# A change to a kernel

A Trainium2 kernel in raw Bass. Each change is traced through the code before it is run; then its result is given, and at the end why.

## The inputs

From the reference program:

~~~python
D_MODEL = 1024
BATCH = 1
SEQ = 2048
DEPTH = 1
DEC_BATCH = 8
DEC_SEQ = 1
PAST_LEN = 16384
PAGE_SIZE = 128
N_HEADS = 8
N_KV_HEADS = 2
HEAD_DIM = 64
Q_GROUP = N_HEADS // N_KV_HEADS
ATTN_DIM = N_HEADS * HEAD_DIM
KV_DIM = N_KV_HEADS * HEAD_DIM
WINDOW = 128
ATTN_BLOCK = WINDOW
ROPE_THETA = 10000.0
ATTN_SCALE = HEAD_DIM ** -0.5
CONV_CH = D_MODEL - ATTN_DIM
CONV_WIDTH = 31
MIX_DIM = ATTN_DIM + CONV_CH
IN_DIM = ATTN_DIM + 2 * KV_DIM + 2 * CONV_CH
N_GROUPS = 4
EXPERTS_PER_GROUP = 8
N_EXPERTS = N_GROUPS * EXPERTS_PER_GROUP
TOP_K_IN_GROUP = 2
D_FF_EXPERT = 256
DISPATCH_BLOCK = 128
LN_EPS = 1e-5
NEG_INF = -1e30
ALPHA = (2.0 * DEPTH) ** 0.25
BETA = (8.0 * DEPTH) ** -0.25
kernel_name = "hymba_swa_sink_conformer_hiermoe_step"
_drawn_inputs = setup_inputs
def setup_inputs(seed: int = 0) -> dict:
    key = jax.random.key(seed)
    ks = jax.random.split(key, 24)
    def nrm(k, shape, scale):
        return jax.random.normal(k, shape, jnp.float32) * scale
    col_scale = jnp.ones((IN_DIM,), jnp.float32).at[ATTN_DIM + KV_DIM:ATTN_DIM + 2 * KV_DIM].set(BETA)
    return {
        "x_prompt": nrm(ks[0], (BATCH, SEQ, D_MODEL), 1.0),
        "x_sample": nrm(ks[1], (DEC_BATCH, DEC_SEQ, D_MODEL), 1.0),
        "cache_k": nrm(ks[2], (DEPTH, DEC_BATCH, WINDOW, N_KV_HEADS, HEAD_DIM), 1.0),
        "cache_v": nrm(ks[3], (DEPTH, DEC_BATCH, WINDOW, N_KV_HEADS, HEAD_DIM), 0.5),
        "state_conv": nrm(ks[4], (DEPTH, DEC_BATCH, CONV_WIDTH - 1, CONV_CH), 0.5),
        "w_in": nrm(ks[5], (DEPTH, D_MODEL, IN_DIM), D_MODEL ** -0.5) * col_scale,
        "b_in": nrm(ks[6], (DEPTH, IN_DIM), 0.02),
        "sinks": nrm(ks[7], (DEPTH, N_HEADS), 1.0),
        "conv_w": nrm(ks[8], (DEPTH, CONV_WIDTH, CONV_CH), CONV_WIDTH ** -0.5),
        "conv_b": nrm(ks[9], (DEPTH, CONV_CH), 0.02),
        "ln_conv_g": 1.0 + nrm(ks[10], (DEPTH, CONV_CH), 0.05),
        "ln_conv_b": nrm(ks[11], (DEPTH, CONV_CH), 0.02),
        "w_out": nrm(ks[12], (DEPTH, MIX_DIM, D_MODEL), MIX_DIM ** -0.5) * BETA,
        "b_out": nrm(ks[13], (DEPTH, D_MODEL), 0.02),
        "ln1_g": 1.0 + nrm(ks[14], (DEPTH, D_MODEL), 0.05),
        "ln1_b": nrm(ks[15], (DEPTH, D_MODEL), 0.02),
        "w_router_group": nrm(ks[16], (DEPTH, D_MODEL, N_GROUPS), D_MODEL ** -0.5),
        "w_router_expert": nrm(ks[17], (DEPTH, D_MODEL, N_GROUPS, EXPERTS_PER_GROUP), D_MODEL ** -0.5),
        "w1": nrm(ks[18], (DEPTH, N_EXPERTS, D_MODEL, D_FF_EXPERT), D_MODEL ** -0.5),
        "w3": nrm(ks[19], (DEPTH, N_EXPERTS, D_MODEL, D_FF_EXPERT), D_MODEL ** -0.5),
        "w2": nrm(ks[20], (DEPTH, N_EXPERTS, D_FF_EXPERT, D_MODEL), D_FF_EXPERT ** -0.5) * BETA,
        "ln2_g": 1.0 + nrm(ks[21], (DEPTH, D_MODEL), 0.05),
        "ln2_b": nrm(ks[22], (DEPTH, D_MODEL), 0.02),
    }
def setup_inputs(seed=0):
    import zlib
    import numpy as np
    out = dict(_drawn_inputs(seed))
    spreads = {}
    factors = {'sinks': 59.807,
     'conv_b': 4.322,
     'ln_conv_g': 3.164,
     'ln_conv_b': 7.161,
     'ln2_b': 2.834,
     'b_out': 3.217}
    for name, (base, spread) in spreads.items():
        noise = np.random.default_rng([zlib.crc32(name.encode()), seed]).standard_normal(out[name].shape)
        drawn = base * np.exp(spread * noise) if base else spread * noise
        out[name] = __import__('jax').numpy.asarray(drawn.astype(out[name].dtype))
    for name, factor in factors.items():
        out[name] = (out[name] * factor).astype(out[name].dtype)
    return out
~~~

## The kernel

This version passes the check below. Parts that the changes do not touch are left out, as marked.

~~~python
from contextlib import ExitStack
import numpy as np
import concourse.bass as bass
from concourse import mybir
F32 = mybir.dt.float32
I32 = mybir.dt.int32
U32 = mybir.dt.uint32
ALU = mybir.AluOpType
ACT = mybir.ActivationFunctionType
AX = mybir.AxisListType.X
P = 128
D = 1024
SEQ = 2048
DEC = 8
HEADS, KVH, HD = 8, 2, 64
# ... lines 16 to 23 left out
NG, EPG = 4, 8
NE = NG * EPG
FF = 256
# ... lines 27 to 32 left out
KD = D // P
CC = CH // P
NT = SEQ // P
TOK = SEQ + DEC
PAIRS = 2 * TOK
U = P // 2
NU = (PAIRS + NE * U - 2) // U
NB = -(-NU // 2)
RING = 3
WR = 4
WCOLS = 2 * KD * FF + 2 * D
# ... lines 44 to 46 left out
MAXC = -(-TOK // P)
NBT = 2 * NB
assert NBT <= P
UN = 6
CAP = MAXC * P
# ... lines 52 to 123 left out
def after(eng, sem, tile, per=1):
    if isinstance(tile, int) and tile < 0:
        return
    eng.wait_ge(sem, (tile + 1) * per)
# ... lines 128 to 139 left out
def layer(nc, a, o, scratch):
    with ExitStack() as ctx:
        s = {n: ctx.enter_context(nc.semaphore(n)) for n in SEMS}
        def sb(name, cols, dt=F32, rows=P):
            return ctx.enter_context(nc.sbuf_tensor(name, [rows, cols], dt))
# ... lines 145 to 147 left out
        h_dram, acc_dram, slots_dram, u_dram, conv_dram, at_dram = scratch
# ... lines 149 to 155 left out
        wmem = big[:, 8192:32768]
        assert WR * WCOLS <= 32768 - 8192
        w_up = view(big[:, 0:2 * KD * FF], m=2, k=KD, f=FF).rearrange("p m k f -> p k m f")
# ... lines 159 to 164 left out
        ln_g, ln_b, bx = (lnx[:, D * i:D * (i + 1)] for i in range(3))
# ... lines 166 to 170 left out
        counts = sb("counts", NE)
        slot_v = [sb(f"slot_v{i}", 4) for i in range(2)]
        slot_i = [sb(f"slot_i{i}", 2, I32) for i in range(2)]
# ... lines 174 to 178 left out
        def take(cols):
            at = used[0]
# ... lines 181 to 223 left out
        NROW = DEC * (TAPS - 1) // 2
# ... lines 225 to 229 left out
        lst, lmv, lrs, lve = sm[:, 72:84], sm[:, 84:86], sm[:, 86:87], sm[:, 87:88]
# ... lines 231 to 233 left out
        e2s = [sm[:, 126:128], sm[:, 128:130]]
        g2s, r2s = sm[:, 130:132], sm[:, 132:134]
        route = sb("route", 5 * NE)
        le, ohs, rk, ttr_out = (route[:, NE * i:NE * (i + 1)] for i in range(4))
        oh1 = [sm[:, 134:134 + NE], sm[:, 166:166 + NE]]
        oh2 = [sm[:, 198:198 + NE], route[:, 4 * NE:5 * NE]]
# ... lines 240 to 243 left out
        M0 = ctx.enter_context(nc.psum_tensor("M0", [P, 512], F32))
# ... lines 245 to 257 left out
        tab = view(sb("tab", 2 * UN)[:, :], j=UN, w=2)
# ... lines 259 to 262 left out
        nblk_i = sb("nblk_i", 1, I32)
# ... lines 264 to 266 left out
        block_i = sb("block_i", 3 * NBT + 4 * UN, I32)
# ... lines 268 to 279 left out
        OUT_IN = [NT] + list(range(NT))
# ... lines 281 to 285 left out
        def rows_of(tile):
            return DEC if tile == NT else P
        def set_bank(half, i):
            at = (i % KVH) * 4 * P + (i // KVH) * 2 * P
            return (bank_S, bank_T)[half][:, at:at + 2 * P]
        def rows_at(tile, side):
            at = side * HD if tile == NT else 0
# ... lines 293 to 299 left out
        def _(sp):
# ... lines 301 to 307 left out
            def load_w_conv(piece, k0, k1):
                src = a["w_conv"].rearrange("p (k n) -> p k n", k=KD)[:, k0:k1, :]
                sp.dma_start(w_conv[:, k0:k1, :], src).then_inc(s[f"wc_in{piece}"], 16)
# ... lines 311 to 330 left out
            sp.dma_start(slots_dram, a["slots"]).then_inc(s["slots_in"], 16)
# ... lines 332 to 335 left out
            for src, dst in (("cache_k", "new_k_sample"), ("cache_v", "new_v_sample")):
                sp.dma_start(o[dst][:, 0:WIN - 1, :], a[src][:, 1:WIN, :]).then_inc(s["s_kc"], 16)
# ... lines 338 to 355 left out
            def load_matrix(i, q, m):
                e, at = i * WR + q, q * WCOLS + 2 * D * m
                k = 2 if m == 2 else KD
                if not isinstance(e, int):
                    sp.wait_ge(s["eids_ok"], 1)
                if not isinstance(e, int) or e:
                    sp.wait_ge(s[f"w{m}_ld"], e * 16)
                src = a[("w1", "w3", "w2")[m]][bass.ds(q * EPG + i, 1)].rearrange("e (p k) n -> (e p) (k n)", k=k)
                sp.dma_start(wmem[:, at:at + 2 * D], src).then_inc(s[f"w{m}_ld"], 16)
# ... lines 365 to 384 left out
            def load_x(c):
                tile = OUT_IN[c]
                after(sp, s["o1_ev"], c - 2)
                if tile == NT:
                    for half in range(2):
                        cols = slice(512 * half, 512 * (half + 1))
# ... lines 391 to 393 left out
            def store_h(c):
                tile = OUT_IN[c]
                n = rows_of(tile)
                after(sp, s["h_ok"], c)
                sp.dma_start(h_dram[P * tile:P * tile + n, :], r[c % 2][0:n, :]).then_inc(s[f"h_out{c % 2}"], 16)
                sp.dma_start(acc_dram[P * tile:P * tile + n, :], r[c % 2][0:n, :]).then_inc(s[f"h_out{c % 2}"], 16)
            for step in range(STEPS):
# ... lines 401 to 424 left out
                if step == 3:
                    sp.dma_start(ln_g, a["ln1_g"].partition_broadcast(P)).then_inc(s["ln1_in"], 16)
                    sp.wait_ge(s["pe_sB"], 1)
                    sp.dma_start(ln_b, a["ln1_b"].partition_broadcast(P)).then_inc(s["ln1_in"], 16)
                if CHUNKS - 1 in CHUNK_OF[step]:
                    sp.wait_ge(s["cv_ev"], CHUNKS)
                    dst = conv_dram.rearrange("(w i) (c h p) -> c h i w p", i=32, c=2, h=2)
                    for part, (lo, hi) in enumerate(((0, 16), (16, WINS))):
                        for h in range(2):
                            for c in range(2):
                                at = h * 64 + c * 32
                                sp.dma_start(dst[c, h][:, lo:hi, :], conv_sb[at:at + 32, lo:hi, :]).then_inc(s[f"cvd_st{part}"], 16)
                        if part == 0:
# ... lines 438 to 459 left out
                if c + 2 <= NT:
                    if c >= 1:
                        load_attn(c + 2)
                    load_x(c + 2)
                if 1 <= c <= 3 * (WR - 1):
                    if c == 4:
                        sp.wait_ge(s["cvd_st1"], 64)
                    load_matrix(0, 1 + (c - 1) // 3, (c - 1) % 3)
# ... lines 468 to 474 stand in the diff
                sp.wait_ge(s["eids_ok"], 1)
                sp.wait_ge(s["pe_dn"], done)
                load(i, q)
            with sp.Fori(1, NE // WR) as i:
                for q in range(WR):
                    replace(i, q)
            sp.wait_ge(s["y_out"], 16 * n_blocks)
            for t in range(NT + 1):
                n = rows_of(t)
                sp.dma_start(out_t[0:n, t], acc_dram[t * P:t * P + n, :]).then_inc(s[f"c_in{group_of(t)}"], 16)
            for t in range(NT + 1):
                n = rows_of(t)
# ... lines 487 to 493 left out
        def _(pe):
            mm, tr = nc.tensor.matmul, nc.tensor.transpose
            def conv_in(i):
                lhs, n = xT_of(i), rows_of(CONV_IN[i])
# ... lines 498 to 507 left out
            def project_in(dst, load, c0, c1, sem):
                lhs, n = xT_of(load), rows_of(LOADS[load])
# ... lines 510 to 532 left out
            def flip(bank, sm_h, sem):
                for i in range(4):
                    for w in range(2):
                        at = (2 * i + w) * P
                        last = tr(bank[:, at:at + P], sm_h[:, i, w * P:(w + 1) * P], ident)
                last.then_inc(sem, 1)
            def values(t, half, pt):
                pt4 = pt.rearrange("p (g kv) w t -> p g kv w t", kv=KVH)
                for w in range(2):
                    key_tile = t if w == t % 2 else t - 1
                    for kv in range(KVH):
                        last = mm(M0[kv * HD:(kv + 1) * HD, half * 2 * P:(half + 1) * 2 * P],
# ... lines 545 to 547 left out
            def conv_part(chunk, part):
                if part == 0:
# ... lines 550 to 554 left out
                for slot in range(4 * part, 4 * part + 4):
# ... lines 556 to 560 left out
                if part == 1:
                    last.then_inc(s["pe_cv"], 1)
            def sample_piece(step):
                if step == 1:
# ... lines 565 to 575 left out
                    for c in range(CC):
                        for i in range(2):
                            at = (c // 2) * 512 + (c % 2) * 2 * NROW + i * NROW
# ... lines 579 to 590 left out
                elif step == 3:
                    pe.wait_ge(s["sA_ev"], 2)
                    tr(M0[0:64, 128:256], sT, ident).then_inc(s["pe_sC"], 1)
                elif step == 4:
                    pe.wait_ge(s["s_p"], 1)
                    tr(M0[:, 128:192], Ps, ident[0:64, 0:64]).then_inc(s["pe_sD"], 1)
# ... lines 597 to 652 left out
            def rank(c):
                n = rows_of(OUT_IN[c])
                after(pe, s["oh_ok"], c)
                after(pe, s["rk_ev"], c - 1)
                mm(M0[0:n, 64:64 + NE], C["before"][0:n, 0:n], ohs[0:n, :], start=True, stop=True)
                mm(M0[:, 64 + NE:64 + 2 * NE], C["ones"][0:n, :], ohs[0:n, :], start=True, stop=True).then_inc(s["pe_rk"], 1)
# ... lines 659 to 730 left out
            for c in range(1, NT + 3):
                if 2 <= c <= NT:
                    project_out(c, 0, "pe_o0")
                if c + 1 <= NT:
                    turn_z(c + 1)
                if 0 <= c - 2:
                    if c == 2:
                        after(pe, s["at_ev"], NT - 1)
# ... lines 739 to 748 stand in the diff
                          start=True, stop=True)
                if q == 0:
                    last.then_inc(s["pe_dn"], 1)
            last.then_inc(s["pe_tab"], 1)
            pe.wait_ge(s["eids_ok"], 1)
            n_blocks = pe.value_load(nblk_i[0:1, :], min_val=PAIRS // P + 1, max_val=NB)
            def turn(b, j, i):
                pe.wait_ge(s[f"xg_in{j}"], 16 * (i + 1))
# ... lines 757 to 760 left out
            def weights_at(b):
                return pe.value_load(block_i[0:1, bass.ds(2 * b + NBT, 1)], min_val=0, max_val=(WR - 1) * WCOLS)
            def up(b, j, i):
                loaded = pe.value_load(block_i[0:1, bass.ds(2 * b, 1)], min_val=16, max_val=16 * NE)
                off = weights_at(b)
# ... lines 766 to 768 left out
                after(pe, s["g_ok"], b - RING)
                both = wmem[:, bass.ds(off, 2 * KD * FF)].rearrange("p (m k f) -> p k m f", m=2, k=KD)
                lower, upper = (UP[j][h * U:(h + 1) * U, :].rearrange("p (m f) -> p m f", m=2) for h in range(2))
                for k in range(KD):
                    if k % (KD // 2) == 0:
                        after(pe, s[f"wu{k // (KD // 2)}_ok"], b)
                    mm(lower, xgT[:, k, 0:U], both[:, k], start=(k == 0), stop=(k == KD - 1))
                    last = mm(upper, xgT[:, k, U:P], w_up[:, k], start=(k == 0), stop=(k == KD - 1))
                    if k == KD // 2 - 1:
                        last.then_inc(s["pe_mid"], 1)
                last.then_inc(s["pe_up"], 1)
            def turn_g(b):
                after(pe, s["g_ok"], b)
                after(pe, s["gT_ev"], b - 1)
                for k in range(2):
                    last = tr(M0[:, k * P:(k + 1) * P], gu[:, k::2], ident)
                last.then_inc(s["pe_gT"], 1)
            def down(b):
                loaded = pe.value_load(block_i[0:1, bass.ds(2 * b, 1)], min_val=16, max_val=16 * NE)
                off = weights_at(b)
# ... lines 789 to 793 left out
                for half in range(2):
                    cols = slice(half * 512, (half + 1) * 512)
                    for k in range(2):
                        mm(bank_S[0:U, cols], gT[:, k, 0:U], wmem[:, bass.ds(off + 2 * KD * FF + k * D + half * 512, 512)],
                           start=(k == 0), stop=(k == 1))
                        last = mm(bank_S[U:P, cols], gT[:, k, U:P], w_dn[:, k, cols], start=(k == 0), stop=(k == 1))
                last.then_inc(s["pe_dn"], 1)
            turn(0, 0, 0)
            for b in range(RING):
# ... lines 803 to 805 left out
                turn(b + 1, (b + 1) % RING, (b + 1) // RING)
                if b:
                    down(b - 1)
            with pe.Fori(1, NB // RING) as i:
                for j in range(RING):
                    b = i * RING + j
                    with pe.If(b < n_blocks):
                        up(b, j, i)
                    with pe.If(b - 1 < n_blocks):
                        turn_g(b - 1)
                    with pe.If(b + 1 < n_blocks):
                        turn(b + 1, (j + 1) % RING, i + (j + 1) // RING)
                    with pe.If(b - 1 < n_blocks):
                        down(b - 1)
            with pe.If(NB - 1 < n_blocks):
                turn_g(NB - 1)
                down(NB - 1)
        @block.scalar
        def _(act):
            fn = nc.scalar.activation
            for dst, src in ((b_conv, a["b_in"][:, QKV:].partition_broadcast(P)),
                             (b_qkv, a["b_in"][:, 0:QKV].partition_broadcast(P)), (cw.rearrange("p c j -> p (c j)"), a["cw"]),
                             (nsink[:, :], a["sinks_set"].partition_broadcast(P)), (wr[:, :], a["wr"])):
                act.dma_start(dst, src).then_inc(s["params_in"], 16)
# ... lines 830 to 832 left out
            for i, tile in enumerate(CONV_IN):
                n = rows_of(tile)
                after(act, s["c_ev"], i)
                fn(cgb[i % 2][0:n, :], cgb[i % 2][0:n, :], ACT.Sigmoid).then_inc(s["sig_ok"], 1)
            def exps(smx, c0, sem_in, sem_out, t):
# ... lines 838 to 841 left out
                fn(es[:, c0:c0 + G], dd[:, c0:c0 + G], ACT.Exp).then_inc(sem_out, 1)
            def sample_piece(step):
                if step == 1:
                    act.wait_ge(s["pe_sA"], 1)
                    for c in range(CC):
                        at = (c // 2) * 512 + (c % 2) * 2 * NROW
                        fn(ext[:, c, :, 0:TAPS - 1], bank_S[:, at:at + 2 * NROW].rearrange("p (b j) -> p b j", b=DEC), ACT.Copy)
                    fn(ext[:, :, :, TAPS - 1], view(M0[:, 64:96], c=CC, b=DEC), ACT.Copy)
                    fn(KsT[:, :, 0:WIN - 1], T8[:, :, 0:WIN - 1], ACT.Copy)
                    fn(KsT[:, :, WIN - 1], M0[:, 96:96 + DEC], ACT.Copy)
                    fn(qTs.rearrange("p g b -> p (g b)"), M0[:, 0:32], ACT.Copy).then_inc(s["sA_ev"], 1)
                elif step == 2:
                    act.wait_ge(s["pe_sB"], 1)
                    sT4 = view(sT, b=DEC, kv=KVH, g=G)
                    for kv, bank in enumerate((M0[:, 0:DEC * G], bank_T[:, 0:DEC * G])):
                        last = fn(sT4[:, :, kv, :], view(bank, b=DEC, g=G), ACT.Copy)
                    last.then_inc(s["sA_ev"], 1)
                elif step == 3:
                    act.wait_ge(s["sm_ok"], 1)
                    fn(Ps, M0[0:64, 128:256], ACT.Exp, bias=s_nm, scale=SCALE, accum_out=s_rs)
                    fn(s_es, s_dd, ACT.Exp).then_inc(s["s_exp"], 1)
                elif step == 4:
                    act.wait_ge(s["pe_sD"], 1)
                    fn(PTs, M0[:, 128:192], ACT.Copy).then_inc(s["sD_ev"], 1)
                elif step == 5:
                    act.wait_ge(s["pe_sF"], 1)
                    o_v = M0[:, 256:256 + 64].rearrange("p (b kv g) -> p kv g b", b=DEC, kv=KVH)
                    fn(mix_sT[0:HD, 0:G], o_v[0:HD, 0], ACT.Copy)
                    fn(mix_sT[HD:P, 0:G], o_v[HD:P, 1], ACT.Copy).then_inc(s["s_fin"], 1)
                elif step == 6:
                    act.wait_ge(s["pe_sN"], 1)
                    fn(cn[0][0:DEC, :], M0[0:DEC, :], ACT.Copy).then_inc(s["sN_ev"], 1)
            def normal_conv(c):
                n = rows_of(OUT_IN[c])
                after(act, s["cnm_ok"], c)
                after(act, s["pe_z"], c - 2)
                fn(z[c % 2][0:n, :], cn[c % 2][0:n, :], ACT.Identity, bias=cnm[c % 2][0:n, :],
                   scale=crs[c % 2][0:n, :]).then_inc(s["z_ev"], 1)
            def swish_conv(c):
                n = rows_of(OUT_IN[c])
                after(act, s["zl_ok"], c)
                fn(zsig[:, :, 0:n], zlin[:, :, 0:n], ACT.Sigmoid).then_inc(s["zs_ok"], 1)
            def scale_h(c):
                n = rows_of(OUT_IN[c])
                after(act, s["dg_ok"], c)
                after(act, s["lrs_ok"], c)
                fn(r[c % 2][0:n, :], r[c % 2][0:n, :], ACT.Copy, scale=lrs[0:n, :]).then_inc(s["lz_ok"], 1)
            def gate_exps(c):
                n = rows_of(OUT_IN[c])
                after(act, s["ro_nm"], c)
                fn(eg4[0:n, :], lg8[0:n, 0:NG], ACT.Exp, bias=ngm[0:n, :], scale=1.0, accum_out=gsum[0:n, :]).then_inc(s["ro_e1"], 1)
                after(act, s["ro_d"], c)
                fn(re2[0:n, :], rd[0:n, :], ACT.Exp).then_inc(s["ro_e2"], 1)
            def turned_h(c):
                n = rows_of(OUT_IN[c])
                after(act, s["pe_hT"], c)
                after(act, s["pe_ro"], c - 1)
                fn(hT[:, :, 0:n], T8[:, :, 0:n], ACT.Copy).then_inc(s["hT_ev"], 1)
            for step in range(STEPS):
                t = step - 2
                S, VB = 0 <= t < NT, 0 <= t - 1 < NT
                if S:
# ... lines 904 to 906 left out
                    fn(qT.rearrange("p g t -> p (g t)"), bank_S[:, 0:AD], ACT.Copy)
                    fn(kT2[:, (t % 2) * P:(t % 2 + 1) * P], bank_S[:, AD:AD + P], ACT.Copy).then_inc(s["T_ev"], 1)
                if VB:
                    after(act, s["pe_vB"], t - 1)
                    after(act, s["at_st"], t - 2, per=16)
                    fn(at_sb, M0[:, :], ACT.Copy).then_inc(s["at_ev"], 1)
# ... lines 913 to 921 left out
                if S:
                    after(act, s["pe_fA"], t)
                    fn(ptA.rearrange("p i w t -> p (i w t)"), bank_T[:, :], ACT.Copy).then_inc(s["ptA_ev"], 1)
                if step == NT + 1:
                    swish_conv(1)
                for chunk in CHUNK_OF[step]:
                    after(act, s["pe_cv"], chunk)
                    fn(conv_sb[:, :, chunk * 8:chunk * 8 + 8], M1[:, :].rearrange("p (j w) -> p w j", j=8),
                       ACT.Copy).then_inc(s["cv_ev"], 1)
                if S:
                    after(act, s["pe_fB"], t)
                    fn(ptB.rearrange("p i w t -> p (i w t)"), bank_S[:, :], ACT.Copy).then_inc(s["ptB_ev"], 1)
# ... lines 934 to 955 stand in the diff
                after(act, s["pe_xg"], b)
                after(act, s["pe_up"], b - 1)
                fn(xgT.rearrange("p k t -> p (k t)"), bank_T[:, :], ACT.Copy).then_inc(s["xgT_ev"], 1)
            def gated(b, j):
                after(act, s["pe_up"], b)
                after(act, s["g_ok"], b - 1)
                fn(sg, UP[j][:, 0:FF], ACT.Sigmoid).then_inc(s["a_sig"], 1)
            def result(b, j, j6):
                after(act, s["pe_dn"], b + 1)
                after(act, s["y_out"], b - RING, per=16)
                fn(ye[:, j * D:j * D + 512], bank_S[:, 0:512], ACT.Copy, scale=tab[:, j6, 1:2]).then_inc(s["y_ev0"], 1)
            def second_unit(b):
# ... lines 968 to 999 stand in the diff
                slots(b + RING + 1, (b + RING + 1) % UN)
            with act.Fori(1, (NB + UN) // UN) as i:
                for j in range(UN):
                    b = i * UN + j
                    with act.If(b < n_blocks):
# ... lines 1005 to 1012 stand in the diff
                        copy_down(b)
                    with act.If(b + RING + 1 < n_blocks):
                        slots(b + RING + 1, (j + RING + 1) % UN)
            for t in range(NT + 1):
                n = rows_of(t)
                act.wait_ge(s["c_dg"], t + 1)
                act.wait_ge(s["c_rs"], 1 + group_of(t))
                zz = out_t[0:n, t]
                fn(zz, zz, ACT.Copy, scale=c_rs[0:n, t:t + 1]).then_inc(s["c_z"], 1)
        @block.vector
        def _(v):
            tt, ts, stt = nc.vector.tensor_tensor, nc.vector.tensor_scalar, nc.vector.scalar_tensor_tensor
            cp, ttr = nc.vector.tensor_copy, nc.vector.tensor_tensor_reduce
            v.memset(lg8, NEG)
            v.memset(counts[:, :], 0.0)
            v.wait_ge(s["params_in"], 16 * (5 + DEC))
            v.wait_ge(s["const_in"], 16)
            ts(nsink[:, :], nsink[:, :], -1.0, None, ALU.mult)
            ts(s_ns, s_ns, -1.0, None, ALU.mult)
            for i, tile in enumerate(CONV_IN):
                n, b = rows_of(tile), i % 2
                after(v, s["pe_x"], i)
                side = rows_at(tile, 1)
                tt(cgb[b][0:n, :], CG[b][side, :], b_conv[side, CH:], ALU.add)
                after(v, s["u_st"], i - 2, per=16)
                tt(u[b][0:n, :], CA[b][0:n, :], b_conv[0:n, 0:CH], ALU.add).then_inc(s["c_ev"], 1)
                after(v, s["sig_ok"], i)
                v.drain()
                tt(u[b][0:n, :], u[b][0:n, :], cgb[b][0:n, :], ALU.mult).then_inc(s["u_ok"], 1)
            def softmax_max(half, smx, sem_pe, sem_ev, sem_nm, sem_flip, t):
# ... lines 1043 to 1048 left out
                for i in range(G):
                    last = ttr(smx[:, i, :], set_bank(half, i), mask, 1.0, 3 * NEG, ALU.add, ALU.max, mx[:, c0 + i:c0 + i + 1])
                last.then_inc(sem_ev, 1)
                v.drain()
                stt(nm[:, c0:c0 + G], mx[:, c0:c0 + G], -SCALE, nsink[:, c0:c0 + G], ALU.mult, ALU.min)
                v.drain()
                tt(dd[:, c0:c0 + G], nm[:, c0:c0 + G], nsink[:, c0:c0 + G], ALU.subtract).then_inc(sem_nm, 1)
            def softmax_norm(half, smx, sem_exp, sem_ok, t):
                after(v, sem_exp, t)
                c0 = half * G
                tt(li[:, c0:c0 + G], rs[:, c0:c0 + G], es[:, c0:c0 + G], ALU.add)
# ... lines 1060 to 1062 left out
                for i in range(G):
                    last = ts(smx[:, i, :], smx[:, i, :], li[:, c0 + i:c0 + i + 1], None, ALU.mult)
                last.then_inc(sem_ok, 1)
            def rotate(dst, c0, heads, tile):
                n = rows_of(tile)
                cs = C["rope"][0:n, tile * 2 * HALF:(tile + 1) * 2 * HALF].rearrange("p (w i) -> p w i", w=2)
                cols = slice(c0, c0 + heads * HD)
                qv, rc = (b[0:n, cols].rearrange("p (h i) -> p h i", i=HALF) for b in (qk, rot_c))
                tt(rc, qv, cs[:, 0:1, :].broadcast_to([n, 2 * heads, HALF]), ALU.mult)
                tt(qv, qv, cs[:, 1:2, :].broadcast_to([n, 2 * heads, HALF]), ALU.mult)
# ... lines 1073 to 1075 left out
                tt(d4[:, :, 0, :], c4[:, :, 0, :], s4[:, :, 1, :], ALU.subtract)
                return tt(d4[:, :, 1, :], c4[:, :, 1, :], s4[:, :, 0, :], ALU.add)
            def sample_conv():
                v.wait_ge(s["sA_ev"], 1)
                for c in range(CC):
                    tt(prod[:, c], ext[:, c], cw[:, c:c + 1, 0:TAPS].broadcast_to([P, DEC, TAPS]), ALU.mult)
# ... lines 1082 to 1088 left out
            def sample_max():
                v.wait_ge(s["pe_sC"], 1)
                nc.vector.tensor_reduce(s_mx, M0[0:64, 128:256], AX, ALU.max)
                v.drain()
                stt(s_nm, s_mx, -SCALE, s_ns, ALU.mult, ALU.min)
                v.drain()
                tt(s_dd, s_nm, s_ns, ALU.subtract).then_inc(s["sm_ok"], 1)
            def sample_norm():
                v.wait_ge(s["s_exp"], 1)
                tt(s_li, s_rs, s_es, ALU.add)
# ... lines 1099 to 1101 left out
                ts(Ps, Ps, s_li, None, ALU.mult).then_inc(s["s_p"], 1)
            def conv_stats(c):
                n, b = rows_of(OUT_IN[c]), c % 2
                if OUT_IN[c] == NT:
# ... lines 1106 to 1112 left out
            def gain_conv(c, bank=M1):
                n = rows_of(OUT_IN[c])
                after(v, s["pe_z"], c)
                for q in range(CC):
                    last = ts(zlin[:, q, 0:n], bank[:, q * P:q * P + n], cw[:, q, TAPS + 1:TAPS + 2],
                              cw[:, q, TAPS + 2:TAPS + 3], ALU.mult, ALU.add)
                last.then_inc(s["zl_ok"], 1)
            def mix_conv(c):
                n = rows_of(OUT_IN[c])
                after(v, s["zs_ok"], c)
                after(v, s["pe_o1"], c - 2)
                tt(mix_of(c)[:, G:KD, 0:n], zlin[:, :, 0:n], zsig[:, :, 0:n], ALU.mult).then_inc(s["mix_ok"], 1)
            def add_half(c, half):
                n, b = rows_of(OUT_IN[c]), c % 2
                cols = slice(512 * half, 512 * (half + 1))
# ... lines 1128 to 1138 left out
                rows = rows_at(OUT_IN[c], half)
                stt(r[b][0:n, cols], xb[b][rows, cols], ALPHA, OUT[c][half][rows, :], ALU.mult, ALU.add
                    ).then_inc(s[f"o{half}_ev"], 1)
            def norm_h(c):
                n, b = rows_of(OUT_IN[c]), c % 2
                v.drain()
                for i in range(2):
                    nc.vector.bn_stats(lst[0:n, 6 * i:6 * i + 6], r[b][0:n, 512 * i:512 * (i + 1)])
                v.drain()
                after(v, s["lrs_ok"], c - 1)
# ... lines 1149 to 1154 stand in the diff
                after(v, s["ro_e1"], c - 1)
                cp(lg8[0:n, 0:NG], M0[0:n, 0:NG])
                cp(le[0:n, :], M0[0:n, NG:NG + NE]).then_inc(s["ro_ev"], 1)
                v.drain()
                nc.vector.max(g8[0:n, :], lg8[0:n, :])
                v.drain()
                nc.vector.max_index(gi_u[0:n, :], g8[0:n, :], lg8[0:n, :])
                ts(ngm[0:n, :], g8[0:n, 0:1], -1.0, None, ALU.mult).then_inc(s["ro_nm"], 1)
                v.drain()
                cp(gidx[0:n, :], gi_u[0:n, 0:1])
                v.drain()
                ts(pen[0:n, :], C["iota"][0:n, 0:NG], gidx[0:n, :], NEG, ALU.not_equal, ALU.mult)
                v.drain()
                le3 = le[0:n, :].rearrange("p (e g) -> p e g", g=NG)
                tt(le3, le3, pen[0:n, :].unsqueeze(1).broadcast_to([n, EPG, NG]), ALU.add)
# ... lines 1170 to 1174 left out
                tt(rd[0:n, :], v8[0:n, 1:2], v8[0:n, 0:1], ALU.subtract).then_inc(s["ro_d"], 1)
                v.drain()
                cp(e2s[c % 2][0:n, :], ei_u[0:n, 0:2])
                v.drain()
                after(v, s["pe_rk"], c - 1)
                ts(oh1[c % 2][0:n, :], C["iota"][0:n, 0:NE], e2s[c % 2][0:n, 0:1], None, ALU.is_equal)
                ts(oh2[c % 2][0:n, :], C["iota"][0:n, 0:NE], e2s[c % 2][0:n, 1:2], None, ALU.is_equal)
                v.drain()
                tt(ohs[0:n, :], oh1[c % 2][0:n, :], oh2[c % 2][0:n, :], ALU.add).then_inc(s["oh_ok"], 1)
            def route_gate(c):
                n, b = rows_of(OUT_IN[c]), c % 2
                after(v, s["ro_e1"], c)
                after(v, s["ro_e2"], c)
                stt(rr[0:n, :], re2[0:n, :], 1.0, gsum[0:n, :], ALU.add, ALU.mult)
                v.drain()
                nc.vector.reciprocal(g2s[0:n, 0:1], rr[0:n, :])
                v.drain()
                tt(g2s[0:n, 1:2], g2s[0:n, 0:1], re2[0:n, :], ALU.mult)
                v.drain()
                after(v, s[f"sc_out{b}"], c // 2 - 1, per=32)
# ... lines 1195 to 1206 stand in the diff
                v.drain()
                stt(slot_i[b][0:n, :], e2s[b][0:n, :], float(CAP), r2s[0:n, :], ALU.mult, ALU.add).then_inc(s["slot_ok"], 1)
            for step in range(STEPS):
                t = step - 2
                I, S = step <= NT, 0 <= t < NT
                tile = QKV_IN[step] if I else None
                n = rows_of(tile)
                if S:
                    softmax_max(0, smA, s["pe_scA"], s["scA_ev"], s["nmA_ok"], s["pe_fA"], t)
                    softmax_max(1, smB, s["pe_scB"], s["scB_ev"], s["nmB_ok"], s["pe_fB"], t)
                    softmax_norm(0, smA, s["expA_ok"], s["pA_ok"], t)
                if I:
                    if tile == NT:
                        after(v, s["pe_x"], NT + 1)
                        half, side = QKV // 2, rows_at(NT, 1)
                        tt(qk[0:n, 0:half], P0[0:n, 0:half], b_qkv[0:n, 0:half], ALU.add)
                        tt(qk[0:n, half:], P1[side, 0:AD + KVD - half], b_qkv[side, half:AD + KVD], ALU.add).then_inc(s["q_ev"], 1)
                    else:
                        after(v, s["pe_q"], step - 1)
                        tt(qk[0:n, 0:AD], P0[0:n, :], b_qkv[0:n, 0:AD], ALU.add).then_inc(s["q_ev"], 1)
# ... lines 1227 to 1238 left out
                if step == 9:
                    gain_conv(0, M0)
# ... lines 1241 to 1246 left out
                if I:
                    after(v, s["pe_x"], NT + 1 + step)
                    if tile == NT:
                        tt(v_s[0:n, :], P1[side, 2 * KVD:QKV // 2], b_qkv[side, AD + KVD:], ALU.add).then_inc(s["kv_ev"], 1)
                    else:
                        tt(qk[0:n, AD:], P1[0:n, 0:KVD], b_qkv[0:n, AD:AD + KVD], ALU.add)
                        tt(V[tile % 3][0:n, :], P1[0:n, KVD:2 * KVD], b_qkv[0:n, AD + KVD:], ALU.add).then_inc(s["kv_ev"], 1)
                    v.drain()
                    if step == 1:
                        v.wait_ge(s["s_row"], 48)
                    rotate(k_r, AD, KVH, tile).then_inc(s["rope_k"], 1)
                if step == 1:
                    sample_conv()
            gain_conv(1)
# ... lines 1261 to 1268 stand in the diff
                    gain_conv(c + 1)
                if c <= NT:
                    add_half(c, 0)
                if 0 <= c - 2 <= NT:
# ... lines 1273 to 1286 stand in the diff
            v.drain()
            nc.vector.tensor_tensor_scan(cum, C["ones"][:, 0:NE], nblk, 0.0, ALU.mult, ALU.add)
            v.drain()
            ts(le_b[0:NBT, :], cum[0:NBT, :], C["tok"][0:NBT, 0:1], None, ALU.is_le)
            ts(ceil_i[0:1, :], cum[0:1, :], 1.0, None, ALU.add)
            v.drain()
            E = NE - 1
            ttr(junk0[0:NBT, 0:E], le_b[0:NBT, 0:E], C["ones"][0:NBT, 0:E], 1.0, 0.0, ALU.mult, ALU.add, bex[0:NBT, :])
            ttr(junk1[0:NBT, 0:E], le_b[0:NBT, 0:E], nblk[0:NBT, 0:E], 1.0, 0.0, ALU.mult, ALU.add, base[0:NBT, :])
            ttr(junk2[0:NBT, 0:E], le_b[0:NBT, 0:E], C["slot_step"][0:NBT, 0:E], 1.0, 0.0, ALU.mult, ALU.add, woff[0:NBT, :])
            ts(whole_i[0:1, :], ceil_i[0:1, :], 1, None, ALU.arith_shift_right)
            v.drain()
            ts(block_q[0:NBT, 0:1], bex[0:NBT, :], 16.0, 16.0, ALU.mult, ALU.add)
            tt(at_b[0:NBT, :], C["tok"][0:NBT, 0:1], base[0:NBT, :], ALU.subtract)
            cp(block_q[0:NBT, 1:2], woff[0:NBT, :])
            v.drain()
            stt(at_e[0:NBT, :], bex[0:NBT, :], 2.0 * MAXC, at_b[0:NBT, :], ALU.mult, ALU.add)
            v.drain()
            ts(block_q[0:NBT, 2:3], at_e[0:NBT, :], float(U), None, ALU.mult).then_inc(s["tab_build"], 1)
            cp(nblk_i[0:1, :], whole_i[0:1, NE - 1:NE])
# ... lines 1307 to 1310 left out
            cp(block_i[0:1, 0:3 * NBT], M0[0:1, 0:3 * NBT]).then_inc(s["eids_ok"], 1)
            v.drain()
            n_blocks = v.value_load(nblk_i[0:1, :], min_val=PAIRS // P + 1, max_val=NB)
            def swiglu(b, j):
                after(v, s["a_sig"], b)
                tt(gs, UP[j][:, 0:FF], sg, ALU.mult)
                v.drain()
                after(v, s["pe_gT"], b - 1)
                tt(gu, UP[j][:, FF:2 * FF], gs, ALU.mult).then_inc(s["g_ok"], 1)
            def turned(b):
                after(v, s["pe_gT"], b)
                after(v, s["pe_dn"], b)
                cp(gT.rearrange("p k t -> p (k t)"), M0[:, 0:FF]).then_inc(s["gT_ev"], 1)
            def result(b, j, j6):
                after(v, s["pe_dn"], b + 1)
                after(v, s["y_out"], b - RING, per=16)
                ts(ye[:, j * D + 512:(j + 1) * D], bank_S[:, 512:], tab[:, j6, 1:2], None, ALU.mult).then_inc(s["y_ev1"], 1)
            for b in range(UN):
                if b:
                    turned(b - 1)
                swiglu(b, b % RING)
                if b:
                    result(b - 1, (b - 1) % RING, b - 1)
            with v.Fori(1, (NB + UN) // UN) as i:
                for j in range(UN):
                    b = i * UN + j
                    with v.If(b - 1 < n_blocks):
                        turned(b - 1)
                    with v.If(b < n_blocks):
                        swiglu(b, j % RING)
                    with v.If(b - 1 < n_blocks):
                        result(b - 1, (j - 1) % RING, (j - 1) % UN)
            v.memset(c_ve, 1.0)
            v.wait_ge(s["ln2_in"], 32)
            for t in range(NT + 1):
                n = rows_of(t)
# ... lines 1347 to 1357 left out
                stt(zz, zz, c_mv[0:n, t, 0:1], ln_g[0:n, :], ALU.subtract, ALU.mult).then_inc(s["c_dg"], 1)
        @block.gpsimd
        def _(g):
# ... lines 1361 to 1368 left out
            for i in range(2):
                src = a["state_conv"].rearrange("(i b) j n -> i (b j) n", i=2)[i]
                g.dma_start(state_n[0:NROW, i], src).then_inc(s["s_state"], 16)
# ... lines 1372 to 1382 left out
            def rstd_conv(c):
                n, b = rows_of(OUT_IN[c]), c % 2
# ... lines 1385 to 1390 left out
                gtt(cve[b][0:n, :], cmv[b][0:n, 0:1], crs[b][0:n, :], ALU.mult)
                g.drain()
                gts(cnm[b][0:n, :], cve[b][0:n, :], -1.0, None, ALU.mult).then_inc(s["cnm_ok"], 1)
            def rstd_h(c):
                n = rows_of(OUT_IN[c])
# ... lines 1396 to 1398 left out
                gtt(lrs[0:n, :], lve[0:n, :], C["mhalf"][0:n, :], ALU.pow).then_inc(s["lrs_ok"], 1)
# ... lines 1400 to 1403 left out
            def scatter(c):
                n, b = rows_of(OUT_IN[c]), c % 2
                if c == 0:
                    g.wait_ge(s["slots_in"], 16)
                after(g, s["slot_ok"], c)
                for k in range(2):
                    g.indirect_dma_start(slots_dram, bass.IndirectOffsetOnAxis(ap=slot_i[b][0:n, k:k + 1], axis=0),
                                         slot_v[b][0:n, 2 * k:2 * k + 2], None).then_inc(s[f"sc_out{b}"], 16)
            def bias_h(c):
                n = rows_of(OUT_IN[c])
                after(g, s["lz_ok"], c)
                gtt(r[c % 2][0:n, :], r[c % 2][0:n, :], ln_b[0:n, :], ALU.add).then_inc(s["h_ok"], 1)
# ... lines 1416 to 1418 left out
            gts(bx, bx, 1.0 / ALPHA, None, ALU.mult)
            g.drain()
            bias_x(0)
            for c in range(NT + 4):
                if c + 2 <= NT:
                    rstd_conv(c + 2)
                if c + 1 <= NT:
                    bias_x(c + 1)
                if 0 <= c - 3:
# ... lines 1428 to 1433 stand in the diff
            hold_ge(s["h_out1"], 16 * NT)
            hold_ge(s["dummy_out"], 80)
            n_blocks = g.value_load(nblk_i[0:1, :], min_val=PAIRS // P + 1, max_val=NB)
            def gather(b, j, j6, n):
                hold_ge(s[f"tab_in{j6}"], 32 * (n + 1))
                hold(s["pe_xg"], b - RING)
                gcp(idx[:, j6:j6 + 1], tab[:, j6, 0:1]).then_inc(s["idx_ok"], 1)
                hold_ge(s["idx_ok"], b + 1)
                g.indirect_dma_start(xg[j], None, h_dram,
                                     bass.IndirectOffsetOnAxis(ap=idx[:, j6:j6 + 1], axis=0)).then_inc(s[f"xg_in{j}"], 16)
            def add_rows(b, j, j6):
# ... lines 1445 to 1448 left out
                g.indirect_dma_start(acc_dram, bass.IndirectOffsetOnAxis(ap=idx[:, j6:j6 + 1], axis=0),
                                     ye[:, j * D:(j + 1) * D], None, compute_op=ALU.add).then_inc(s["y_out"], 16)
            for b in range(RING):
                gather(b, b, b, 0)
            for b in range(UN):
                gather(b + RING, b % RING, (b + RING) % UN, (b + RING) // UN)
                if b:
                    add_rows(b - 1, (b - 1) % RING, b - 1)
            with g.Fori(1, (NB + UN) // UN) as i:
                for j in range(UN):
                    b = i * UN + j
                    with g.If(b + RING < n_blocks):
                        gather(b + RING, j % RING, (j + RING) % UN, i + (j + RING) // UN)
                    with g.If(b - 1 < n_blocks):
                        add_rows(b - 1, (j - 1) % RING, (j - 1) % UN)
            for m in range(3):
                g.wait_ge(s[f"w{m}_ld"], 16 * NE)
            for t in range(NT + 1):
                for q, (lo, hi) in enumerate(RSTD):
                    if t == max(0, lo - 1):
                        n = rows_of(lo) if hi - lo == 1 else P
                        g.wait_ge(s["c_ve"], q + 1)
                        gtt(c_rs[:, lo:hi], c_ve[:, lo:hi], C["mhalf"].broadcast_to([P, hi - lo]), ALU.pow).then_inc(s["c_rs"], 1)
                n = rows_of(t)
                g.wait_ge(s["c_z"], t + 1)
                gtt(out_t[0:n, t], out_t[0:n, t], ln_b[0:n, :], ALU.add).then_inc(s["c_y"], 1)
INS = {
# ... lines 1476 to 1479 left out
    "w1": (NE, D, FF), "w3": (NE, D, FF), "w2": (NE, FF, D), "ln2_g": (1, D), "ln2_b": (1, D),
# ... lines 1481 to 1489 left out
def kernel(**inputs):
# ... lines 1491 to 1498 left out
    h_dram = nc.dram_tensor("h_rows", (TOK + 2 * P, D), F32, kind="Internal").ap()
    acc_dram = nc.dram_tensor("sum_rows", (TOK + 2 * P, D), F32, kind="Internal").ap()
    slots_dram = nc.dram_tensor("slot_rows", (NE * CAP, 2), F32, kind="Internal").ap()
    u_dram = nc.dram_tensor("u_rows", (SEQ + 32, CH), F32, kind="Internal").ap()
    conv_dram = nc.dram_tensor("conv_rows", (SEQ, CH), F32, kind="Internal").ap()
    at_dram = nc.dram_tensor("attn_cols", (NT, P, AD), F32, kind="Internal").ap()
    layer(nc, a, o, (h_dram, acc_dram, slots_dram, u_dram, conv_dram, at_dram))
    got = run_bass_kernel_spmd(nc, [arrays], core_ids=[0]).results[0]
    return tuple(got[f"out_{name}"].reshape(shape) for name, (_, shape) in OUTS.items())
~~~

## The check

Each version is built for the chip and then run in the instruction-level simulator with its race detector on. The run must end, and the outputs must be finite and agree with the reference within bounds. A version can fail by a data race, a semaphore race, a deadlock, NaN or inf, wrong values, a read of memory that it has not written, or a refusal by the build. The simulator fills memory that was never written with NaN and refuses most reads of bytes that still belong to an earlier tile. The race detector takes semaphore waits and drains, with what follows from them, as order. Queue order serves between TensorE's matmuls and transposes, except in the row-tile case below; on another engine it does not order a compute instruction's write after an earlier compute instruction's read, whatever the distance. It also counts as data races, when nothing orders them, two engines on one PSUM bank and 32-partition quadrant, reads included; two matmuls from different row tiles of one tiling mode into one bank and quadrant; and two Pool instructions in which different Q7 cores both read or both write the same 16 partitions, the cores being counted from each operand's start partition. A wait on an engine's compute instruction covers its earlier compute instructions. Most reads of SBUF or PSUM bytes last written under another tensor's name are refused, padding included.

## Change 1, to the kernel above

~~~diff
--- before.py
+++ after.py
@@ -468,7 +468,16 @@
             store_h(NT)
             sp.dma_start(ln_g, a["ln2_g"].partition_broadcast(P)).then_inc(s["ln2_in"], 16)
             sp.dma_start(ln_b, a["ln2_b"].partition_broadcast(P)).then_inc(s["ln2_in"], 16)
+            def list_half(b, h):
+                at = sp.value_load(block_i[0:1, bass.ds(2 * b + h + 2 * NBT, 1)], min_val=0, max_val=NE * CAP - U)
+                sp.dma_start(tab[h * U:(h + 1) * U, b], slots_dram[bass.ds(at, U), :]).then_inc(s[f"tab_in{b}"], 16)
+            sp.wait_ge(s["sc_out0"], 32 * (NT // 2 + 1))
+            sp.wait_ge(s["sc_out1"], 32 * (NT // 2))
             sp.wait_ge(s["eids_ok"], 1)
+            list_half(0, 0)
+            for b in range(1, RING + 1):
+                list_half(b, 0)
+                list_half(b, 1)
             n_blocks = sp.value_load(nblk_i[0:1, :], min_val=PAIRS // P + 1, max_val=NB)
             def replace(i, q):
                 done = sp.value_load(cum_i[0:1, bass.ds((i - 1) * WR + q, 1)], min_val=1, max_val=NB + 1)
@@ -739,10 +748,12 @@
                     router(c - 2)
                 if c <= NT:
                     project_out(c, 1, "pe_o1")
-                if 0 <= c - 2:
+                if 0 <= c - 2 and c - 1 != NT:
                     rank(c - 2)
                 if 0 <= c - 1 <= NT:
                     turn_h(c - 1)
+                if c - 1 == NT:
+                    rank(c - 2)
             pe.wait_ge(s["tab_build"], 1)
             for q in range(3):
                 last = mm(M0[0:1, q * NBT:(q + 1) * NBT], block_q[0:NBT, q:q + 1], ident[0:NBT, 0:NBT],
@@ -934,22 +945,23 @@
                 if step == NT:
                     normal_conv(1)
             for c in range(NT + 3):
-                if 0 <= c - 1 <= NT:
+                if 0 <= c - 1 < NT:
                     scale_h(c - 1)
                 if c + 2 <= NT:
                     normal_conv(c + 2)
                 if 2 <= c + 1 <= NT:
                     swish_conv(c + 1)
-                if 0 <= c - 2:
+                if 0 <= c - 2 and c - 1 != NT:
                     gate_exps(c - 2)
                 if 0 <= c - 1 <= NT:
                     turned_h(c - 1)
-            act.wait_ge(s["eids_ok"], 1)
+                if c - 1 == NT:
+                    gate_exps(c - 2)
             act.wait_ge(s["sc_out0"], 32 * (NT // 2 + 1))
             act.wait_ge(s["sc_out1"], 32 * (NT // 2))
-            n_blocks = act.value_load(nblk_i[0:1, :], min_val=PAIRS // P + 1, max_val=NB)
-            def slots(b, j6):
-                for h in range(2):
+            act.wait_ge(s["eids_ok"], 1)
+            def slots(b, j6, halves=(0, 1)):
+                for h in halves:
                     at = act.value_load(block_i[0:1, bass.ds(2 * b + h + 2 * NBT, 1)], min_val=0, max_val=NE * CAP - U)
                     act.dma_start(tab[h * U:(h + 1) * U, j6], slots_dram[bass.ds(at, U), :]).then_inc(s[f"tab_in{j6}"], 16)
             def turned(b):
@@ -968,32 +980,31 @@
                 loaded = act.value_load(block_i[0:1, bass.ds(2 * b + 1, 1)], min_val=16, max_val=16 * NE)
                 off = act.value_load(block_i[0:1, bass.ds(2 * b + 1 + NBT, 1)], min_val=0, max_val=(WR - 1) * WCOLS)
                 return loaded, off
-            def copy_up(b, part):
+            def copy_up(b):
                 loaded, off = second_unit(b)
                 for m in range(2):
                     act.wait_ge(s[f"w{m}_ld"], loaded)
-                if part == 0:
-                    after(act, s["pe_mid"], b - 1)
-                else:
-                    after(act, s["pe_up"], b - 1)
-                ks = slice(part * KD // 2, (part + 1) * KD // 2)
-                src = wmem[:, bass.ds(off, 2 * KD * FF)].rearrange("p (m k f) -> p m k f", m=2, k=KD)[:, :, ks, :]
-                fn(w_up.rearrange("p k m f -> p m k f")[:, :, ks, :], src, ACT.Copy).then_inc(s[f"wu{part}_ok"], 1)
+                for part in range(2):
+                    if part == 0:
+                        after(act, s["pe_mid"], b - 1)
+                    else:
+                        after(act, s["pe_up"], b - 1)
+                    ks = slice(part * KD // 2, (part + 1) * KD // 2)
+                    src = wmem[:, bass.ds(off, 2 * KD * FF)].rearrange("p (m k f) -> p m k f", m=2, k=KD)[:, :, ks, :]
+                    fn(w_up.rearrange("p k m f -> p m k f")[:, :, ks, :], src, ACT.Copy).then_inc(s[f"wu{part}_ok"], 1)
             def copy_down(b):
                 loaded, off = second_unit(b)
                 act.wait_ge(s["w2_ld"], loaded)
                 after(act, s["pe_dn"], b)
                 fn(big[:, 2 * KD * FF:WCOLS], wmem[:, bass.ds(off + 2 * KD * FF, 2 * D)], ACT.Copy).then_inc(s["wd_ok"], 1)
-            for b in range(RING + 1):
-                slots(b, b)
-            copy_up(0, 0)
-            copy_up(0, 1)
+            slots(0, 0, (1,))
+            copy_up(0)
             turned(0)
+            n_blocks = act.value_load(nblk_i[0:1, :], min_val=PAIRS // P + 1, max_val=NB)
             for b in range(UN):
                 gated(b, b % RING)
                 turned(b + 1)
-                copy_up(b + 1, 0)
-                copy_up(b + 1, 1)
+                copy_up(b + 1)
                 if b:
                     result(b - 1, (b - 1) % RING, b - 1)
                 copy_down(b)
@@ -1005,8 +1016,7 @@
                         gated(b, j % RING)
                     with act.If(b + 1 < n_blocks):
                         turned(b + 1)
-                        copy_up(b + 1, 0)
-                        copy_up(b + 1, 1)
+                        copy_up(b + 1)
                     with act.If(b - 1 < n_blocks):
                         result(b - 1, (j - 1) % RING, (j - 1) % UN)
                     with act.If(b < n_blocks):
@@ -1149,6 +1159,11 @@
                 nc.vector.bn_aggr(lmv[0:n, :], lst[0:n, :]).then_inc(s["lstat_ok"], 1)
                 v.drain()
                 stt(r[b][0:n, :], r[b][0:n, :], lmv[0:n, 0:1], ln_g[0:n, :], ALU.subtract, ALU.mult).then_inc(s["dg_ok"], 1)
+            def finish_h(c):
+                n, b = rows_of(OUT_IN[c]), c % 2
+                v.drain()
+                after(v, s["lrs_ok"], c)
+                stt(r[b][0:n, :], r[b][0:n, :], lrs[0:n, :], ln_b[0:n, :], ALU.mult, ALU.add).then_inc(s["h_ok"], 1)
             def route_top(c):
                 n = rows_of(OUT_IN[c])
                 after(v, s["pe_ro"], c)
@@ -1195,12 +1210,14 @@
                 ts(slot_v[b][0:n, 1::2], g2s[0:n, :], 1.0 / ALPHA, None, ALU.mult)
                 tile = OUT_IN[c]
                 cp(slot_v[b][0:n, 0::2], C["tok"][0:n, tile:tile + 1].broadcast_to([n, 2]))
-            def route_rank(c):
-                n, b = rows_of(OUT_IN[c]), c % 2
+            def route_count(c):
+                n = rows_of(OUT_IN[c])
                 after(v, s["pe_rk"], c)
                 tt(rk[0:n, :], M0[0:n, 64:64 + NE], counts[0:n, :], ALU.add)
                 v.drain()
                 tt(counts[:, :], counts[:, :], M0[:, 64 + NE:64 + 2 * NE], ALU.add).then_inc(s["rk_ev"], 1)
+            def route_slot(c):
+                n, b = rows_of(OUT_IN[c]), c % 2
                 ttr(ttr_out[0:n, :], oh1[b][0:n, :], rk[0:n, :], 1.0, 0.0, ALU.mult, ALU.add, r2s[0:n, 0:1])
                 v.drain()
                 ttr(ttr_out[0:n, :], oh2[b][0:n, :], rk[0:n, :], 1.0, 0.0, ALU.mult, ALU.add, r2s[0:n, 1:2])
@@ -1261,8 +1278,11 @@
             mix_conv(1)
             v.wait_ge(s["ln1_in"], 48)
             for c in range(NT + 4):
-                if 0 <= c - 3:
-                    route_rank(c - 3)
+                if 0 <= c - 3 < NT - 1:
+                    route_count(c - 3)
+                    route_slot(c - 3)
+                if c == NT + 1:
+                    finish_h(NT)
                 if c + 2 <= NT:
                     conv_stats(c + 2)
                 if 2 <= c + 1 <= NT:
@@ -1273,14 +1293,23 @@
                     route_top(c - 2)
                 if 2 <= c + 1 <= NT:
                     mix_conv(c + 1)
+                if c == NT + 1:
+                    route_count(NT - 1)
                 if 0 <= c - 2 <= NT:
                     route_gate(c - 2)
+                if c == NT + 1:
+                    route_slot(NT - 1)
                 if c <= NT:
                     add_half(c, 1)
                     norm_h(c)
+            n = rows_of(OUT_IN[NT])
+            route_count(NT)
+            ttr(ttr_out[0:n, :], oh1[NT % 2][0:n, :], rk[0:n, :], 1.0, 0.0, ALU.mult, ALU.add, r2s[0:n, 0:1])
             v.drain()
+            ttr(ttr_out[0:n, :], oh2[NT % 2][0:n, :], rk[0:n, :], 1.0, 0.0, ALU.mult, ALU.add, r2s[0:n, 1:2])
             ts(ceil_i[:, :], counts[:, :], 1.0, U - 1.0, ALU.max, ALU.add)
             v.drain()
+            stt(slot_i[NT % 2][0:n, :], e2s[NT % 2][0:n, :], float(CAP), r2s[0:n, :], ALU.mult, ALU.add).then_inc(s["slot_ok"], 1)
             ts(whole_i[:, :], ceil_i[:, :], 6, None, ALU.arith_shift_right)
             v.drain()
             cp(nblk, whole_i[:, :])
@@ -1428,6 +1457,7 @@
                     scatter(c - 3)
                 if c <= NT:
                     rstd_h(c)
+                if c < NT:
                     bias_h(c)
             hold_ge(s["eids_ok"], 1)
             hold_ge(s["h_out0"], 16 * (NT + 2))
~~~

### Trace

1. Hunks in order.
 - SP gains `list_half`: it writes `tab` slots 0 (lower half) and 1 to 3, reads `block_i` and `slots_dram`, and waits `sc_out0/1` and `eids_ok`.
 - PE: at c = NT+1 = 17 `rank(15)` moves behind `turn_h(16)`.
 - ACT: `scale_h(16)` is dropped; `gate_exps(15)` moves behind `turned_h(16)`; the `eids_ok` wait follows the `sc_out` waits.
 - ACT: `slots` takes halves and covers block 0, half 1 up front; `copy_up` merges two parts; `n_blocks` is loaded later.
 - DVE: `finish_h` is new (r, lrs, ln_b, `h_ok`); `route_rank` is split into count and slot; the last two tiles are re-ordered; a tail runs for tile index 16.
 - Pool: `bias_h` runs only for c < NT.

2. Slot lists. SP writes `tab[0:64, 0]`, then both halves of b = 1, 2, 3. ACT `slots(0, 0, (1,))` writes `tab[64:128, 0]`. The removed loop was `range(RING + 1)`, so blocks 0 to 3 are all covered, and the loop's first `slots(b + RING + 1)` is block 4.
 Each `tab_in{b}` receives 2 × 16 = 32, and `gather` holds for `32 * (n + 1)` = 32. With two queues feeding `tab_in0`, can a partial count pass? Only the full 32 satisfies the wait, which is how the Trainium skill says DMA completion must be read, so both halves have landed.
 The next round on slot 0 is block 6, issued by ACT at b = 2. That is after `turned` has waited `pe_xg`, which follows PE's `xg_in` wait and so the gather's `tab_in0` wait. Increments of different rounds cannot mix.

3. Are SP's sources ready? `block_i` and `nblk_i` precede `eids_ok`, which SP awaits. `slots_dram` is finished by scatters 0 to 16: nine even tiles give 9 × 32 = 288 = `32 * (NT // 2 + 1)`, and eight odd tiles give 256. Both are awaited, and Pool's first scatter waited `slots_in`. Offsets run from 2·NBT to 2·NBT+7, inside the third section of `block_i`.
 ACT and DVE read `tab[:, j6, 1:2]` in `result`. Their chain is tab_in, Pool, xg_in, PE, pe_dn, so SP's writes are ordered before them.

4. `finish_h(16)`: who orders r[0], lrs and ln_b? `norm_h(16)` wrote r on the same engine at c = 16, and `v.drain()` opens `finish_h`. lrs comes from Pool's `rstd_h(16)`, awaited as `lrs_ok` ≥ 17. ln_b was covered by `v.wait_ge(s["ln1_in"], 48)`. All operands are SBUF starting at partition 0, and lrs is a [P,1] scalar, which is legal for VectorE.
 The arithmetic is ((r − mean)·g)·rstd + b, the same as `scale_h` followed by `bias_h`. `OUT_IN[16]` is tile 15, so n = 128.

5. `h_ok` now has two producers. Could DVE's increment stand in for Pool's sixteenth? DVE waits `lrs_ok` 17, set by `rstd_h(16)`, which follows `bias_h(15)` in Pool's program; a wait on an engine's compute instruction covers its earlier compute instructions. So the sixteen Pool increments precede DVE's one, and total 17 serves `store_h(16)`.
 The ln2 DMAs overwrite ln_g and ln_b only after `store_h(NT)` has waited for 17, past both `norm_h(16)` and `finish_h(16)`.

6. Waits lost with the removed work. ACT no longer waits `dg_ok` 17, and its next act is `turned_h(16)`, which waits `pe_hT` 17 and `pe_ro` 16. Pool no longer waits `lz_ok` 17; its remaining printed `lz_ok` waits are `bias_h(c)` for c ≤ 15, matched by sixteen `scale_h`. The start of `rstd_h` is left out. Later Pool work sits behind `eids_ok`, which descends from DVE's consumption of `gate_exps(16)` and `router(16)`.

7. Does the new order close a cycle at c = 17?
 - DVE: `route_count(14)` needs `rank(14)`, which PE did at c = 16. `route_slot(14)` follows.
 - `finish_h(16)` needs `rstd_h(16)`. Pool at c = 16 first does `scatter(13)`, whose `slot_ok` DVE set at its own c = 16.
 - `route_top(15)` needs `router(15)`, hence `turned_h(15)`, from ACT's c = 16. It sets `oh_ok` 16.
 - `route_count(15)` needs `rank(15)`; PE first does `turn_h(16)`, fed by the finished `finish_h(16)`.
 - ACT does `turned_h(16)`, then `gate_exps(15)`, fed by `ro_nm` and `ro_d`. `route_gate(15)` then passes.
 At c = 18, `router(16)`, `route_top(16)`, `rank(16)` and `gate_exps(16)` follow normally. No wait points backwards.

8. PSUM M0 with the moved rank. `rank(15)` waits `oh_ok` 15 by tile index, which comes after DVE's copies of the router columns, and DVE goes straight to `after(v, s["pe_rk"], 15)`. PE's next M0 writer is `router(16)`, whose opening lines are left out. In the earlier order DVE read tile 15's ranks still later, at c = 18, with no other printed edge to it; the read has moved earlier, so this change takes away no order there. The table matmuls wait `tab_build`, behind `route_count(16)`.

9. DVE hazards in the split. `route_count` drains between reading counts into rk and rewriting counts. For tile 15, `route_gate(15)`'s drains lie before `route_slot(15)` reads rk. The previous slot's reads of rk and r2s are drained in `finish_h` and `route_top`.
 slot_i[1] was last read by `scatter(13)`; `route_gate(15)` waits `sc_out1` ≥ 224, all seven odd scatters up to 13. slot_i[0] is likewise guarded by `route_gate(16)` with `sc_out0` ≥ 256, up to `scatter(14)`.

10. The tail. After `route_count(16)` the first `ttr` reads rk, drained inside the count. A drain separates it from the second `ttr`, which reuses `ttr_out`, and also settles counts for `ceil_i`. Another drain precedes `stt(slot_i...)`, so r2s columns 0 and 1 are both settled, and `ceil_i` is settled for the shift. `slot_ok` totals 15 + 1 + 1 = 17, enough for `scatter(16)` at Pool c = 19. The placement of `ceil_i` is not printed; no printed line makes it overlap `ttr_out`, r2s or e2s.

11. ACT start-up. `copy_up(b)` keeps both weight waits, then `pe_mid` before the first half and `pe_up` before the second, with one increment each of `wu0_ok` and `wu1_ok`. Loading off once changes no value. `n_blocks` is first used in the `If` blocks of the `Fori`, after its load. The `sc_out` waits before `eids_ok` need Pool and DVE, and through DVE also PE's `rank(16)`; none of these waits for this point of ACT.

12. Weighing. No certain fault appears on the printed lines. The riskiest new access is `finish_h` reading lrs and ln_b and sharing `h_ok`, closed by `after(v, s["lrs_ok"], c)`; next is the tail's un-drained neighbours, closed by its two drains. The forecast is that the version should pass, with residual doubt over the unprinted waits in `router` and `rstd_h` and over scratch placement.

Verdict before the run: it passes the check (chance of passing: 83 in 100).

### Result

The version passed the check. It also gave the right result on a Trainium2 chip.

## Why change 1 passed

A near version failed with a data race:

~~~text
RaceCondition: Single-core race (core 0)
WRITE(slot_v1) without proper synchronization with prior op READ(slot_v1) that updates sc_out1 to 240, but this WRITE only waited on sc_out1 >= 224. The prior op is SDMA packets on SWDGE queue 0 (qPoolDynamic) engines 0,1,2,3,4,5,6,7,8,9,10,11,12,13,14,15 (#33 on engine 0).
Prior Instruction I-10358 :  PL DMACopy out=[dt.float32@slot_rows_set:[[2, 69632], [1, 2]]] in=[dt.float32@slot_v1_set:[[4, 128], [1, 2]], dt.int32@slot_i1_set:[[2, 128], [1, 1]], R[Pool_last_index_10356]] queue=qPoolDynamic mode=Copy oob_is_err=True cce_op=AluOpType.bypass single_packet=False ant_dge_precooked=False  update:S[sc_out1]+=16
[cut]
~~~

From that version to this one:

~~~diff
--- before.py
+++ after.py
@@ -1211,10 +1211,12 @@
                 tile = OUT_IN[c]
                 cp(slot_v[b][0:n, 0::2], C["tok"][0:n, tile:tile + 1].broadcast_to([n, 2]))
-            def route_rank(c):
-                n, b = rows_of(OUT_IN[c]), c % 2
+            def route_count(c):
+                n = rows_of(OUT_IN[c])
                 after(v, s["pe_rk"], c)
                 tt(rk[0:n, :], M0[0:n, 64:64 + NE], counts[0:n, :], ALU.add)
                 v.drain()
                 tt(counts[:, :], counts[:, :], M0[:, 64 + NE:64 + 2 * NE], ALU.add).then_inc(s["rk_ev"], 1)
+            def route_slot(c):
+                n, b = rows_of(OUT_IN[c]), c % 2
                 ttr(ttr_out[0:n, :], oh1[b][0:n, :], rk[0:n, :], 1.0, 0.0, ALU.mult, ALU.add, r2s[0:n, 0:1])
                 v.drain()
@@ -1278,5 +1280,6 @@
             for c in range(NT + 4):
                 if 0 <= c - 3 < NT - 1:
-                    route_rank(c - 3)
+                    route_count(c - 3)
+                    route_slot(c - 3)
                 if c == NT + 1:
                     finish_h(NT)
@@ -1292,15 +1295,14 @@
                     mix_conv(c + 1)
                 if c == NT + 1:
-                    route_rank(NT - 1)
+                    route_count(NT - 1)
                 if 0 <= c - 2 <= NT:
                     route_gate(c - 2)
+                if c == NT + 1:
+                    route_slot(NT - 1)
                 if c <= NT:
                     add_half(c, 1)
                     norm_h(c)
             n = rows_of(OUT_IN[NT])
-            after(v, s["pe_rk"], NT)
-            tt(rk[0:n, :], M0[0:n, 64:64 + NE], counts[0:n, :], ALU.add)
-            v.drain()
-            tt(counts[:, :], counts[:, :], M0[:, 64 + NE:64 + 2 * NE], ALU.add).then_inc(s["rk_ev"], 1)
+            route_count(NT)
             ttr(ttr_out[0:n, :], oh1[NT % 2][0:n, :], rk[0:n, :], 1.0, 0.0, ALU.mult, ALU.add, r2s[0:n, 0:1])
             v.drain()
~~~

`slot_ok` releases `scatter(c)`, which reads both `slot_i` and `slot_v`, but only `route_gate(c)` writes `slot_v`. The increment must therefore follow `route_gate`. For tile index 15 the change runs `route_count(NT - 1)`, then `route_gate(c - 2)` with c = 17, and only then `route_slot(NT - 1)`, whose `stt(slot_i[b]...)` raises `slot_ok`. The drains in `route_slot` and the single increment at its end put both `slot_v` writes ahead of the scatter. Index 16 is safe as well: `route_gate(16)` runs at c = 18, and the tail raises `slot_ok` after the loop.

The near version called the whole `route_rank(NT - 1)`, `slot_ok` included, before `route_gate(15)`. `scatter(15)` could then start on the old `slot_v1`. Seven odd tiles leave `sc_out1` at 224; its first DMA takes it to 240. `route_gate(15)` waits only for 224, which covers `scatter(13)`, so its write has no order after that read, exactly as the message says. In the original kernel `route_rank(15)` ran at c = 18, after `route_gate(15)` at c = 17. The rule comes from the message and the code. On a chip the near version could scatter stale gates (not run).

The trace in hindsight. The forecast was right. One sentence of step 6 is too broad: it puts later Pool work behind `eids_ok`, but scatters 14 to 16 come before that hold and wait for `slot_ok`; nothing in the result turns on it. Step 9 came closest: it places `route_gate(15)` before `route_slot(15)` and counts 224 correctly, but uses that order for rk and `slot_i` only. `slot_v`, the buffer that made the near version fail, is never named, and step 12 ranks `finish_h` as the riskiest access instead. Steps 6, 8 and 10 rested partly on left-out lines (`rstd_h`, `router`, the place of `ceil_i`); the pass settles those doubts for the simulator, and the version's own chip run gave the right result.

To carry over. When a producer routine is moved or split around another, list every buffer that the consumer of its semaphore reads, and check that the writers of all of them precede the increment or are covered by another wait of the consumer; a reuse wait that counts only older consumers does not cover one released early.
